# A change to a kernel

A Trainium2 kernel in Tile for eight cores. Each change is traced through the code before it is run; then its result is given, and at the end why.

## The inputs

From the reference program:

~~~python
D_MODEL = 1024
BATCH = 1
SEQ = 1024
DEPTH = 1
HEAD_DIM = 64
N_ATTN_HEADS = 8
N_KV_GROUPS = 2
HEADS_PER_GROUP = N_ATTN_HEADS // N_KV_GROUPS
ATTN_WIDTH = N_ATTN_HEADS * HEAD_DIM
CONV_WIDTH = D_MODEL - ATTN_WIDTH
KV_WIDTH = N_KV_GROUPS * HEAD_DIM
N_BRANCH = 3
CMP_BLOCK = 32
CMP_STRIDE = 16
CMP_HIDDEN = 4 * HEAD_DIM
SEL_BLOCK = 64
SEL_TOPK = 16
WINDOW = 512
Q_BLOCK = 128
CONV_K = 3
D_FF = 4 * D_MODEL
IN_WIDTH = ATTN_WIDTH + 6 * KV_WIDTH + N_BRANCH * N_ATTN_HEADS + 3 * CONV_WIDTH
EPS = 1e-6
NEG = -1e30
FORCE_BONUS = 1e4
kernel_name = "nsa_shortconv_hymba_trunk"
_drawn_inputs = setup_float32
def setup_float32(seed: int = 0) -> dict:
    key = jax.random.key(0)
    ks = jax.random.split(key, 16)
    f32 = jnp.float32
    def nrm(k, shape, scale):
        return jax.random.normal(k, shape, f32) * scale
    return {
        'x': nrm(ks[0], (BATCH, SEQ, D_MODEL), 1.0),
        'g_mix_norm': 1.0 + nrm(ks[1], (DEPTH, D_MODEL), 0.02),
        'w_in': nrm(ks[2], (DEPTH, D_MODEL, IN_WIDTH), D_MODEL ** -0.5),
        'g_q': 1.0 + nrm(ks[3], (DEPTH, HEAD_DIM), 0.02),
        'g_k': 1.0 + nrm(ks[4], (DEPTH, N_BRANCH, HEAD_DIM), 0.02),
        'pe_cmp': nrm(ks[5], (DEPTH, 2, CMP_BLOCK, HEAD_DIM), 0.1),
        'w_cmp1': nrm(ks[6], (DEPTH, 2, CMP_BLOCK * HEAD_DIM, CMP_HIDDEN), (CMP_BLOCK * HEAD_DIM) ** -0.5),
        'b_cmp1': nrm(ks[7], (DEPTH, 2, CMP_HIDDEN), 0.01),
        'w_cmp2': nrm(ks[8], (DEPTH, 2, CMP_HIDDEN, HEAD_DIM), CMP_HIDDEN ** -0.5),
        'b_cmp2': nrm(ks[9], (DEPTH, 2, HEAD_DIM), 0.01),
        'conv_w': nrm(ks[10], (DEPTH, CONV_K, CONV_WIDTH), CONV_K ** -0.5),
        'g_out': 1.0 + nrm(ks[11], (DEPTH, D_MODEL), 0.02),
        'w_o': nrm(ks[12], (DEPTH, D_MODEL, D_MODEL), (2 * DEPTH * D_MODEL) ** -0.5),
        'g_ffn_norm': 1.0 + nrm(ks[13], (DEPTH, D_MODEL), 0.02),
        'w_up': nrm(ks[14], (DEPTH, D_MODEL, D_FF), D_MODEL ** -0.5),
        'w_down': nrm(ks[15], (DEPTH, D_FF, D_MODEL), (2 * DEPTH * D_FF) ** -0.5),
    }
def setup_float32(seed=0):
    import zlib
    import numpy as np
    out = dict(_drawn_inputs(seed))
    spreads = {}
    factors = {'g_mix_norm': 2.831,
     'g_q': 8.0,
     'g_k': 8.0,
     'b_cmp1': 8.0,
     'b_cmp2': 8.0,
     'g_out': 4.544,
     'g_ffn_norm': 4.103}
    for name, (base, spread) in spreads.items():
        noise = np.random.default_rng([zlib.crc32(name.encode()), seed]).standard_normal(out[name].shape)
        drawn = base * np.exp(spread * noise) if base else spread * noise
        out[name] = __import__('jax').numpy.asarray(drawn.astype(out[name].dtype))
    for name, factor in factors.items():
        out[name] = (out[name] * factor).astype(out[name].dtype)
    return out
def setup_inputs():
    return {k: jnp.asarray(v).astype(jnp.bfloat16) for k, v in setup_float32(0).items()}
~~~

## The kernel

This version passes the check below. Parts that the changes do not touch are left out, as marked.

~~~python
import numpy as np
import ml_dtypes
import concourse.bass as bass
from concourse import mybir
from concourse.libnrt import PhysicalAddress
from concourse.replica_groups import get_dma_mask_from_physical, logical_to_physical_core_id
BF = mybir.dt.bfloat16
F16 = mybir.dt.float16
F32 = mybir.dt.float32
AF = mybir.ActivationFunctionType
ALU = mybir.AluOpType
AX = mybir.AxisListType
POOL = mybir.EngineType.Pool
NEG = -1e30
EPS = 1e-6
MS = 128.0
OW = (256, 256, 256, 256)
PB = {"mp": 3, "sp": 2, "o": 2, "cv": 1}
def input_shard_spec():
    return {
        "w_cmp1": (None, "hbm", None, None),
        "pe_cmp": (None, "hbm", None, None),
        "b_cmp1": (None, "hbm", None),
        "w_cmp2": (None, "hbm", None, None),
        "b_cmp2": (None, "hbm", None),
        "conv_w": (None, None, "hbm"),
        "w_up": (None, None, "hbm"),
        "w_down": (None, "hbm", None),
    }
def _tables():
# ... lines 31 to 37 left out
    cf16 = np.concatenate([eye, blk], axis=1).astype(np.float16)
    n = np.arange(128)[:, None]
    t = np.arange(1024)[None, :]
    cm = np.where((16 * n + 31 <= t) & (n < 63), 0.0, NEG).astype(ml_dtypes.bfloat16)
    aug = np.zeros((8, 7, 3136), np.float32)
    flag = np.ones((8, 18, 1), np.float32)
    tt = np.arange(1024)
    ce = 16 * np.arange(64) + 31
    for r in range(8):
        a, s = r // 2, r % 2
        sl = 2.0 ** -(4 * s + a + 1)
        aug[r, 3:5, :1024] = 1.0
        aug[r, 5, :1024] = -sl * 128 * (tt // 128)
        aug[r, 6, :1024] = -sl * (tt % 128)
        for b, (lo, pos) in enumerate(((1024, tt), (2048, tt), (3072, ce))):
            w = len(pos)
            if b < 2:
                aug[r, b, lo : lo + w] = MS
            aug[r, 3, lo : lo + w] = sl * 128 * (pos // 128)
            aug[r, 4, lo : lo + w] = sl * (pos % 128)
            aug[r, 5:7, lo : lo + w] = 1.0
        if a == 0:
            flag[r, :2] = 0.0
    return cbf, cf16, cm, aug.astype(np.float16), flag
def _phys(arm, r):
    node = int(arm) // 128
    return logical_to_physical_core_id(arm.logical - arm.logical % 8 + r, node)
def _peer(arm, r):
    p = _phys(arm, r)
    pa = PhysicalAddress.from_phys(p)
    return dict(pid=pa.pnc, routing_id=pa.rid, dma_engine_mask=get_dma_mask_from_physical(arm.pa.phys, p))
def _masks(arm, src, dests):
    m = {d: get_dma_mask_from_physical(_phys(arm, src), _phys(arm, d)) for d in dests}
    small = min(m.values(), key=lambda v: bin(v).count("1"))
    rest = {v & ~small for v in m.values()} - {0}
    if any(v != small for v in m.values()) and len(rest) == 1:
        m = {d: small if v == small else v & ~small for d, v in m.items()}
    else:
        m = {d: small for d in dests}
    return m
def _fused(cc, arm, r, moves, sem):
    masks = _masks(arm, r, {d for d, _, _ in moves})
    out = []
    for mask in sorted(set(masks.values())):
        pieces = []
        for d, dst, src in moves:
            if masks[d] == mask:
                p = _peer(arm, d)
                to = bass.Dst(dst, rid=p["routing_id"], pnc=p["pid"], write_sem=sem.sem)
                pieces.append(([bass.Src(src)], [to]))
        out.append(bass.RemoteDMATransfer(pieces=pieces, dma_engine_mask=mask))
    cc.remote_dma_fused(out)
def _fused_incs(arm, r, group):
    return sum(bin(_masks(arm, q, group)[r]).count("1") for q in group)
def _incs(arm, senders):
    return sum(bin(get_dma_mask_from_physical(_phys(arm, r), arm.pa.phys)).count("1") for r in senders)
def kernel(tc, ins, outs):
    nc = tc.nc
    groups = [list(range(8))]
    tabs = _tables()
    d_cbf, d_cf16, d_cm, d_aug, d_flag = [
        nc.inline_tensor(t, name=f"tab{i}") for i, t in enumerate(tabs)
    ]
    nc.scalar.preload_act_table_set("natural_log_exp_and_others")
    pid = nc.sync.partition_id()
    pid_a = nc.scalar.partition_id()
    qa = pid // 2
    sh = pid % 2
    def rsqrt(out, in_, scale):
        nc.scalar.activation(out, in_, AF.Ln, bias=eps_t[0 : out.shape[0], :], scale=scale)
        nc.scalar.activation(out, out, AF.Exp, scale=-0.5)
    from contextlib import ExitStack
    with ExitStack() as es:
# ... lines 111 to 113 left out
        def T(shape, dt, name, tag=None):
            return sb.tile(shape, dt, name=name, tag=tag or name)
        def bank(name, tag, shape=(128, 512), dt=F32):
            return ps.tile(list(shape), dt, name=name, tag=tag, bufs=PB[tag])
        xt = T([128, 2, 1024], BF, "xt")
        xh = T([18, 1024], BF, "xh")
        xo = T([128, 1024], BF, "xo")
        wq = T([128, 8, 256], BF, "wq")
        wkk = T([128, 8, 2, 64], BF, "wkk")
        wv = T([128, 8, 140], BF, "wv")
        wc = T([128, 8, 128], BF, "wc")
        wcv = T([128, 8, 3, 256], BF, "wcv", tag="tg_wcv")
        cbf = T([128, 384], BF, "cbf")
        cf = T([128, 256], F16, "cf")
        cm = T([128, 1024], BF, "cm")
        flag = T([18, 1], F32, "flag")
        vecA = T([10, 128], BF, "vecA")
        vecB = T([41, 128], BF, "vecB")
        w1 = T([128, 16, 256], BF, "w1", tag="tg_w1")
        w2 = T([128, 2, 64], BF, "w2")
        wo = T([128, 8, 1024], BF, "wo")
        wup = T([128, 8, 2048], BF, "wup")
        wdn = T([128, 16, 1024], BF, "wdn")
        Qa = T([128, 1024], F16, "Qa")
        Ks = T([128, 1024], F16, "Ks")
        Kw = T([128, 1024], F16, "Kw")
        Kc = T([128, 128], F16, "Kc")
        V = T([128, 8, 2, 65], BF, "V")
        Vc = T([128, 65], BF, "Vc")
        G = T([128, 8, 3], F32, "G")
        cmp_in = T([64, 8, 16], F32, "cmp_in")
        cvT = T([128, 4, 128], BF, "cvT")
        at = T([128, 8, 64], BF, "at")
        h2p = T([128, 8, 128], BF, "h2p")
        prt = T([128, 1024], BF, "prt")
        ogs = [T([128, 8, w], BF, f"og{i}") for i, w in enumerate(OW)]
        eps_t = T([128, 1], F32, "eps")
        nc.vector.memset(eps_t[:], EPS)
        wz = T([128, 512], BF, "wz")
        nc.vector.memset(wz[:], 0.0)
        for t in (Ks, Qa, Kw):
            nc.vector.memset(t[64:128, :], 0.0)
        nc.vector.memset(Kc[:], 0.0)
        for og in ogs[:2]:
            nc.vector.memset(og[:], 0.0)
        ident = cbf[:, 0:128]
        idf = cf[:, 0:128]
        blk = cf[:, 128:256]
        x_d = ins["x"][0]
        wi = ins["w_in"][0].rearrange("(k p) f -> p k f", p=128)
        for t in range(2):
            nc.sync.dma_start(out=xt[:, t, :], in_=x_d[bass.ds(qa * 256 + 128 * t, 128), :])
        nc.sync.dma_start(out=wq[:], in_=wi[:, :, bass.ds(sh * 256, 256)])
        nc.sync.dma_start(out=xh[0:2, :], in_=x_d[bass.ds((qa * 256 + 1022) % 1024, 2), :])
        nc.sync.dma_start(out=xh[2:18, :], in_=x_d[bass.ds((qa * 256 + 256) % 1024, 16), :])
        for i, t in ((0, wkk), (1, wv)):
            for j in range(2):
                dst = wkk[:, :, j, :] if i == 0 else wv[:, :, 64 * j : 64 * j + 64]
                nc.sync.dma_start(out=dst, in_=wi[:, :, bass.ds(sh * 64 + 768 + 128 * (i + 2 * j), 64)])
        nc.sync.dma_start(out=wv[:, :, 128:140], in_=wi[:, :, bass.ds(sh * 12 + 1280, 12)])
        nc.sync.dma_start(out=flag[:], in_=d_flag[bass.ds(pid, 1)].rearrange("o p f -> (o p) f"))
        nc.sync.dma_start(out=wc[:], in_=wi[:, :, bass.ds(sh * 128 + 512, 128)])
        for i in range(2):
            nc.sync.dma_start(out=wcv[:, :, i, :], in_=wi[:, :, bass.ds(sh * 256 + 1304 + 512 * i, 256)])
        nc.scalar.dma_start(out=cbf[:], in_=d_cbf[:, :])
        nc.scalar.dma_start(out=cf[:], in_=d_cf16[:, :])
        aug = d_aug[bass.ds(pid_a, 1)].rearrange("o p f -> (o p) f")
        nc.scalar.dma_start(out=Ks[64:71, :], in_=aug[:, 1024:2048])
        nc.scalar.dma_start(out=Qa[64:71, :], in_=aug[:, 0:1024])
        nc.scalar.dma_start(out=Kw[64:71, :], in_=aug[:, 2048:3072])
        nc.scalar.dma_start(out=Kc[64:71, 0:64], in_=aug[:, 3072:3136])
        def rowA(n, src):
            k = src.shape[0]
            nc.gpsimd.dma_start(out=vecA[n : n + k, 0 : src.shape[1]], in_=src)
        def row(n, src, c0=0):
            k = src.shape[0]
            nc.gpsimd.dma_start(out=vecB[n : n + k, c0 : c0 + src.shape[1]], in_=src)
        rowA(0, ins["g_mix_norm"][0].rearrange("(k p) -> k p", p=128))
        nc.gpsimd.dma_start(
            out=vecA[8:9, :].rearrange("o (u d) -> o u d", u=2),
            in_=ins["g_q"][0:1, :].unsqueeze(1).to_broadcast([1, 2, 64]),
        )
        rowA(9, ins["g_k"][0:1, 1:3, :].rearrange("o b d -> o (b d)"))
        for og in ogs[2:]:
            nc.gpsimd.memset(og[:], 0.0)
        cc = es.enter_context(
            tc.collective(
                replica_groups=groups,
                shared_outs=[
                    t[:] for t in (Qa, Ks, Kw, V, G, cmp_in, cvT, at, h2p, prt, *ogs)
                ],
                sems=7 + 2 * len(OW),
            )
        )
        S_QK, S_V, S_CMP, S_CV, S_AT, S_H2, S_L = cc.sems[:7]
        S_PR = cc.sems[7 : 7 + len(OW)]
        S_OUT = cc.sems[7 + len(OW) :]
        row(25, ins["pe_cmp"][0, 0].rearrange("(i u) d -> i (u d)", u=2))
        row(22, ins["b_cmp1"][0].rearrange("o (j p) -> (o j) p", p=128))
        row(24, ins["b_cmp2"][0])
        row(24, ins["g_k"][0, 0:1, :], 64)
        row(16, ins["conv_w"][0].rearrange("t (j p) -> (t j) p", p=128))
        nc.gpsimd.dma_start(out=w2[:], in_=ins["w_cmp2"][0, 0].rearrange("(j p) d -> p j d", p=128))
        nc.gpsimd.dma_start(
            out=vecB[0:4, :].rearrange("a (s d) -> a s d", s=2),
            in_=ins["g_out"][0][0:512].rearrange("(s a d) -> a s d", s=2, a=4),
        )
        row(4, ins["g_out"][0][512:1024].rearrange("(k p) -> k p", p=128))
        row(8, ins["g_ffn_norm"][0].rearrange("(k p) -> k p", p=128))
        wo_d = ins["w_o"][0]
        wu_d = ins["w_up"][0].rearrange("(k p) f -> p k f", p=128)
        wd_d = ins["w_down"][0].rearrange("(k p) f -> p k f", p=128)
        def load_cmp(src):
            w1_d = ins["w_cmp1"][0, 0].rearrange("(i p) h -> p i h", p=128)
            nc.vector.tensor_copy(wcv[0:1, 0, 2, 0:1], src)
            nc.sync.dma_start(out=wcv[:, :, 2, :], in_=wi[:, :, bass.ds(sh * 256 + 2328, 256)])
            nc.vector.tensor_copy(w1[0:1, 0:16:8, 0:1], src.unsqueeze(1).to_broadcast([1, 2, 1]))
            for i in range(2):
                nc.sync.dma_start(out=w1[:, 8 * i : 8 * i + 8, :], in_=w1_d[:, 8 * i : 8 * i + 8, :])
        def load_wo(src):
            nc.gpsimd.tensor_copy(wo[0:1, 0:8:4, 0:1], src.unsqueeze(1).to_broadcast([1, 2, 1]))
            nc.gpsimd.tensor_copy(wo[64:65, 0, 0:1], src)
            for s in range(2):
                nc.sync.dma_start(
                    out=wo[64 * s : 64 * s + 64, 0:4, :],
                    in_=wo_d[256 * s : 256 * s + 256, :].rearrange("(a d) f -> d a f", d=64),
                )
            nc.sync.dma_start(out=wo[:, 4:8, :], in_=wo_d[512:1024, :].rearrange("(k p) f -> p k f", p=128))
            nc.sync.dma_start(out=xo[:], in_=x_d[bass.ds(pid * 128, 128), :])
        def load_up(eng, src, i0, i1):
            eng.tensor_copy(
                wup[0:1, 0, 256 * i0 : 256 * i1 : 256], src.to_broadcast([1, i1 - i0])
            )
            for i in range(i0, i1):
                nc.sync.dma_start(out=wup[:, :, 256 * i : 256 * i + 256], in_=wu_d[:, :, 256 * i : 256 * i + 256])
        def load_down(src):
            nc.gpsimd.tensor_copy(wdn[0:1, 0:16:2, 0:1], src.unsqueeze(1).to_broadcast([1, 8, 1]))
            for i in range(8):
                nc.sync.dma_start(out=wdn[:, 2 * i : 2 * i + 2, :], in_=wd_d[:, 2 * i : 2 * i + 2, :])
        es.enter_context(tc.manual_schedule())
        def warm(n, cols=512):
            w = bank("warm", "sp")
            for i in range(n):
                nc.tensor.matmul(w[:, 0:cols], wz[:, 0:128], wz[:, 0:cols], start=True, stop=True)
        warm(10)
        vps = bank("vps", "cv", (128, 1024), BF)
        nc.tensor.transpose(vps[:, 0:10], vecA[:], ident[0:10, 0:10])
        warm(9)
        vA = T([128, 10], F32, "vA")
        gq8 = T([128, 1], F32, "gq8")
        ss = T([128, 4], F32, "ss")
        rs = T([128, 3], F32, "rs")
        junk = T([128, 2, 1024], BF, "junk")
        hn = T([128, 2, 1024], F16, "hn", tag="tg_hn")
        hh = T([18, 1024], F16, "hh")
        hT = T([128, 8, 274], F16, "hT")
        vsrc = T([128, 2, 2, 65], BF, "vsrc")
        B = T([128, 3, 272], F16, "B")
        msr = T([128, 128], F16, "msr")
        nc.vector.memset(vsrc[:, :, :, 64:65], 1.0)
        nc.vector.memset(Vc[:, 0:64], 0.0)
        nc.vector.memset(Vc[:, 64:65], 1.0)
        nc.vector.memset(msr[:], 0.0)
        nc.vector.memset(msr[0:1, 0:64], MS)
        nc.gpsimd.memset(B[:], 0.0)
        sts, mhs = [], []
        for c in range(4):
            st = T([128, 2, 2, 2], F32, f"st{c}")
            nc.gpsimd.memset(st[:], -3e38)
            sts.append(st)
            mh = T([128, 2, 3], F16, f"mh{c}")
            nc.gpsimd.memset(mh[:], 0.0)
            mhs.append(mh)
        g_mix = vA[:, 0:8].unsqueeze(2)
        nc.scalar.activation(junk[:, 0, :], xt[:, 0, :], AF.Square, accum_out=ss[:, 0:1])
        nc.scalar.activation(junk[:, 1, 0:512], xt[:, 1, 0:512], AF.Square, accum_out=ss[:, 1:2])
        nc.vector.scalar_tensor_tensor(
            junk[:, 1, 512:1024], xt[:, 1, 512:1024], 1.0, xt[:, 1, 512:1024], ALU.mult, ALU.mult, accum_out=ss[:, 3:4]
        )
        rsqrt(rs[:, 0:1], ss[:, 0:1], 1.0 / 1024)
        nc.vector.tensor_tensor(ss[:, 1:2], ss[:, 1:2], ss[:, 3:4], ALU.add)
        nc.vector.tensor_copy(vA[:], vps[:, 0:10])
        nc.vector.tensor_scalar(gq8[:], vA[:, 8:9], 0.125, None, ALU.mult)
        rsqrt(rs[:, 1:2], ss[:, 1:2], 1.0 / 1024)
        for t in range(2):
            nc.vector.tensor_scalar(hn[:, t, :], xt[:, t, :], rs[:, t : t + 1], None, ALU.mult)
        for t in range(2):
            tpa = bank(f"tpa{t}", "mp", (128, 5, 128), F16)
            tpb = bank(f"tpb{t}", "o", (128, 3, 128), F16)
            for k in range(8):
                tp = tpa[:, k, :] if k < 5 else tpb[:, k - 5, :]
                nc.tensor.transpose(tp, hn[:, t, 128 * k : 128 * k + 128], idf)
            ts = slice(2 + 128 * t, 130 + 128 * t)
            nc.vector.tensor_tensor(hT[:, 0:5, ts], tpa[:], g_mix[:, 0:5].to_broadcast([128, 5, 128]), ALU.mult)
            for k in range(5, 8):
                nc.scalar.activation(hT[:, k, ts], tpb[:, k - 5, :], AF.Copy, scale=vA[:, k : k + 1])
            warm(3)
        QT = T([128, 2, 256], F16, "QT")
        KT = T([128, 256], F16, "KT")
        gsrc = T([128, 4, 2, 3], F32, "gsrc")
        gtmp = T([128, 2, 12], F32, "gtmp")
        vB = T([128, 41], F32, "vB")
        zs = [bank(f"z{m}", t) for m, t in enumerate(("mp", "mp", "sp"))]
        sqs = [wk.tile([128, 256], BF, name="sq", bufs=3) for _ in range(3)]
        rqs = [wk.tile([128, 256], F32, name="rq") for _ in range(3)]
        nrm = [None] * 3
        def proj(m, k0, k1):
            for k in range(k0, k1):
                w = wq[:, k, 128 * m : 128 * m + 128] if m < 2 else wkk[:, k].rearrange("p i d -> p (i d)")
                nc.tensor.matmul(zs[m][:, 0:256], w, hT[:, k, 2:258], start=(k == 0), stop=(k == 7))
        vgb = []
        def vproj(t, k0, k1):
            if t == 0:
                vgb.append(bank("vg", "o"))
            vg = vgb[0]
            for k in range(k0, k1):
                nc.tensor.matmul(
                    vg[:, 256 * t : 256 * t + 140],
                    hT[:, k, 2 + 128 * t : 130 + 128 * t],
                    wv[:, k, :],
                    start=(k == 0),
                    stop=(k == 7),
                )
        def qk_norm(m):
            nrm[m] = bank("nrm", "sp" if m == 2 else "o")
            nc.tensor.matmul(nrm[m][:, 0:256], blk, sqs[m][:], start=True, stop=True)
            rsqrt(rqs[m][:], nrm[m][:, 0:256], 1.0)
            dst, g = (QT[:, m, :], gq8[:]) if m < 2 else (KT[:], vA[:, 9:10])
            nc.vector.scalar_tensor_tensor(dst, zs[m][:, 0:256], g, rqs[m][:], ALU.mult, ALU.mult)
        def square(m):
            nc.scalar.activation(sqs[m][:], zs[m][:, 0:256], AF.Square)
        nc.vector.scalar_tensor_tensor(
            junk[0:18, 0, :], xh[:], 1.0, xh[:], ALU.mult, ALU.mult, accum_out=ss[0:18, 2:3]
        )
        proj(0, 0, 8)
        square(0)
        rsqrt(rs[0:18, 2:3], ss[0:18, 2:3], 1.0 / 1024)
        nc.vector.tensor_tensor(rs[0:18, 2:3], rs[0:18, 2:3], flag[:], ALU.mult)
        nc.vector.tensor_scalar(hh[:], xh[:], rs[0:18, 2:3], None, ALU.mult)
        proj(1, 0, 8)
        square(1)
        qk_norm(0)
        proj(2, 0, 8)
        square(2)
        qk_norm(1)
        vproj(0, 0, 8)
        tph = bank("tph", "mp", (128, 8, 18), F16)
        for k in range(8):
            nc.tensor.transpose(tph[:, k, :], hh[:, 128 * k : 128 * k + 128], idf[0:18, 0:18])
        nc.vector.tensor_tensor(hT[:, :, 258:274], tph[:, :, 2:18], g_mix.to_broadcast([128, 8, 16]), ALU.mult)
        nc.vector.tensor_tensor(hT[:, :, 0:2], tph[:, :, 0:2], g_mix.to_broadcast([128, 8, 2]), ALU.mult)
        qk_norm(2)
        vproj(1, 0, 8)
        vps2 = bank("vps2", "sp", (128, 1024), BF)
        nc.tensor.transpose(vps2[:, 0:41], vecB[:], ident[0:41, 0:41])
        load_cmp(KT[0:1, 0:1])
        vg = vgb[0]
        for t in range(2):
            nc.scalar.activation(
                vsrc[:, t, :, 0:64], vg[:, 256 * t : 256 * t + 128].rearrange("p (b d) -> p b d", b=2), AF.Copy
            )
        vg3 = vg[:].rearrange("p (t c) -> p t c", t=2)
        nc.vector.tensor_scalar(gtmp[:], vg3[:, :, 128:140], -80.0, None, ALU.max)
        nc.scalar.activation(gtmp[:], gtmp[:], AF.Exp, scale=-1.0)
        nc.vector.tensor_copy(vB[:], vps2[:, 0:41])
        nc.vector.tensor_copy(B[:, 2, 0:32].rearrange("p (i u) -> p i u", u=2)[:, :, 0], vB[:, 25:41])
        nc.vector.tensor_scalar(gtmp[:], gtmp[:], 1.0, None, ALU.add)
        nc.vector.reciprocal(
            gsrc[:].rearrange("p h t b -> p t h b"), gtmp[:].rearrange("p t (h b) -> p t h b", b=3)
        )
        cvs = T([128, 2, 2, 128], BF, "cvs")
        zt = {}
        zbank = [None]
        def cv_mm(j, i, h):
            if h == 0:
                zbank[0] = bank("zcv", "mp" if (j, i) == (0, 1) else "cv")
            z = zbank[0]
            for k in range(4 * h, 4 * h + 4):
                nc.tensor.matmul(
                    z[:, 0:258], wcv[:, k, i, 128 * j : 128 * j + 128], hT[:, k, 0:258], start=(k == 0), stop=(k == 7)
                )
            if h == 1:
                t = wk.tile([128, 258], F32, name=f"zt{i}", bufs=1)
                nc.scalar.activation(t[:], z[:, 0:258], AF.Copy)
                zt[i] = t
        def cv_gate():
            nc.gpsimd.tensor_tensor(zt[0][:], zt[1][:], zt[0][:], ALU.mult)
        def cv_post(j):
            ws = []
            for t in range(3):
                wt = wk.tile([128, 256], F32, name=f"cw{t}", bufs=1)
                nc.gpsimd.tensor_scalar(
                    wt[:], zt[0][:, t : t + 256], vB[:, 16 + 2 * t + j : 17 + 2 * t + j], None, ALU.mult
                )
                ws.append(wt)
            nc.gpsimd.tensor_tensor(ws[0][:], ws[0][:], ws[1][:], ALU.add)
            nc.gpsimd.tensor_tensor(ws[0][:], ws[0][:], ws[2][:], ALU.add)
            nc.gpsimd.tensor_tensor(
                cvs[:, :, j, :],
                zt[2][:, 2:258].rearrange("p (s t) -> p s t", s=2),
# ... lines 414 to 416 left out
        CV = [lambda j=j, i=i, h=h: cv_mm(j, i, h) for j in range(2) for i in range(3) for h in range(2)]
        def zc_step():
            zc = bank("zc", "mp")
            for k in range(8):
                nc.tensor.matmul(zc[:, 0:272], wc[:, k, :], hT[:, k, 2:274], start=(k == 0), stop=(k == 7))
            for g in range(2):
                nc.scalar.activation(B[0:64, g, :], zc[64 * g : 64 * g + 64, 0:272], AF.Copy)
                nc.scalar.activation(B[64:128, g, 0:271], zc[64 * g : 64 * g + 64, 1:272], AF.Copy)
        for step in (*CV[0:4], zc_step):
            step()
        for arm in tc.SwitchCoreId([POOL]):
            r = arm.logical % 8
            a, s = r // 2, r % 2
            cs = slice(256 * a, 256 * a + 256)
            mine = [2 * j + s for j in range(4)]
            to = [(a + i) % 4 for i in (1, 2, 3, 0)]
            _fused(
                cc, arm, r,
                [(2 * j + s, Qa[0:64, cs], QT[64 * (j % 2) : 64 * (j % 2) + 64, j // 2, :]) for j in to],
                S_QK,
            )
            _fused(
                cc, arm, r,
                [(2 * j + s, kt[0:64, cs], KT[64 * i : 64 * i + 64, :]) for j in to for i, kt in enumerate((Ks, Kw))],
                S_QK,
            )
            _fused(
                cc, arm, r,
                [(2 * j + s, V[:, 2 * a : 2 * a + 2], vsrc[:]) for j in to]
                + [(2 * j + s, G[:, 2 * a : 2 * a + 2, :], gsrc[:, j]) for j in to],
                S_V,
            )
            cc.wait_inc(S_QK, 2 * _fused_incs(arm, r, mine), acquire=[Ks[:], Kw[:], Qa[:]])
            cc.wait_inc(S_V, _fused_incs(arm, r, mine), acquire=[V[:], G[:]])
        nc.gpsimd.dma_start(out=cm[:], in_=d_cm[:, :])
        hdj = [None]
        y = T([128, 2, 32], F32, "y")
        y2 = T([128, 2, 32], F32, "y2")
        gl = T([128, 2, 32], BF, "gl")
        b1 = T([128, 2], F32, "b1")
        csrc = T([64, 4, 2, 16], F32, "csrc")
        def hd_step(n):
            if n == 0:
                hdj[0] = bank("hd", "o", (128, 2, 3, 16))
            hd = hdj[0]
            j = n // 2
            for i in range(8 * (n % 2), 8 * (n % 2) + 8):
                nc.tensor.matmul(
                    hd[:, j],
                    w1[:, i, 128 * j : 128 * j + 128],
                    B[:, :, 2 * i : 2 * i + 241 : 16],
                    start=(i == 0),
                    stop=(i == 15),
                )
        def gelu1():
            hd = hdj[0]
            nc.vector.tensor_tensor(b1[:], hd[:, :, 2, 0], vB[:, 22:24], ALU.add)
            nc.vector.tensor_tensor(
                y[:],
                hd[:, :, 0:2, :].rearrange("p j g n -> p j (g n)"),
                b1[:].unsqueeze(2).to_broadcast([128, 2, 32]),
                ALU.add,
            )
            nc.vector.tensor_tensor(y2[:], y[:], y[:], ALU.mult)
        def gelu2():
            nc.vector.tensor_scalar(y2[:], y2[:], 0.044715, 1.0, ALU.mult, ALU.add)
            nc.vector.tensor_tensor(y2[:], y2[:], y[:], ALU.mult)
            nc.vector.tensor_scalar(y2[:], y2[:], -1.5957691216057308, 80.0, ALU.mult, ALU.min)
            nc.scalar.activation(y2[:], y2[:], AF.Exp)
        def gelu3():
            nc.vector.tensor_scalar(y2[:], y2[:], 1.0, None, ALU.add)
            nc.vector.reciprocal(y2[:], y2[:])
            nc.vector.tensor_tensor(gl[:], y[:], y2[:], ALU.mult)
        def gelu4():
# ... lines 491 to 493 left out
            nc.vector.tensor_scalar(
                csrc[:],
                cp[0:64, 0:32].rearrange("p (g n) -> p g n", g=2).unsqueeze(1).to_broadcast([64, 4, 2, 16]),
                vB[0:64, 24:25],
                None,
                ALU.add,
            )
            inc = cc.remote_dma_broadcast_einops(
                cmp_in[:],
                csrc[:].rearrange("p a g n -> p (a g) n"),
                remote_sem=S_CMP,
                rearrange="R p S f -> S p R f",
            )
            cc.wait_inc(S_CMP, inc, acquire=[cmp_in[:]])
            load_wo(cmp_in[0:1, 0, 0:1])
        csq = T([128, 4, 128], BF, "csq")
        cg = T([128, 4, 128], BF, "cg")
        def cv_send():
            for arm in tc.SwitchCoreId([POOL]):
                r = arm.logical % 8
                s = r % 2
                for j in (s, 1 - s):
                    cc.remote_dma(cvT[:, 2 * s : 2 * s + 2, :], cvs[:, j], remote_sem=S_CV, **_peer(arm, r - s + j))
                cc.wait_inc(S_CV, _incs(arm, [r, r ^ 1]), acquire=[cvT[:]])
            load_up(nc.gpsimd, cvs[0:1, 0, 1, 0:1], 0, 4)
            nc.gpsimd.tensor_tensor(csq[:], cvT[:], cvT[:], ALU.mult)
            nc.gpsimd.tensor_tensor(
                cg[:], cvT[:], vB[:, 4:8].unsqueeze(2).to_broadcast([128, 4, 128]), ALU.mult
            )
        M_c = cbf[:, 128:256]
# ... lines 524 to 526 left out
        CH = [(6, 7), (4, 5), (2, 3), (0, 1)]
        def qk(out, i, kt, s0, s1, win):
            n = 128 * (s1 - s0)
            masks = []
            if s1 == i + 1:
                masks.append((n - 128, M_c))
            if win and i >= 4 and s0 == i - 4:
                masks.append((0, M_f))
            nc.tensor.matmul(
                out[:, 0:n], Qa[:, 128 * i : 128 * i + 128], kt[:, 128 * s0 : 128 * s1], start=True, stop=not masks
            )
            for mi, (c0, mk) in enumerate(masks):
                nc.tensor.matmul(out[:, c0 : c0 + 128], mk, ident, start=False, stop=(mi == len(masks) - 1))
        def max_units(c):
            units = []
            st = sts[c]
            def both(ti, i):
                n = i + 1
                mp = bank("mp", "mp")
                for b, kt in enumerate((Ks, Kw)):
                    qk(mp[:, 128 * n * b : 128 * n * (b + 1)], i, kt, 0, n, b == 1)
                nc.vector.tensor_reduce(
                    st[:, ti, 0:2, 0],
                    mp[:, 0 : 256 * n].rearrange("p (b k) -> p b k", b=2),
                    axis=AX.X,
                    op=ALU.max,
                )
            def one(ti, i, b, si, s0, s1):
                mp = bank("mp", "mp")
                qk(mp, i, (Ks, Kw)[b], s0, s1, b == 1)
                nc.vector.tensor_reduce(
                    st[:, ti, b, si : si + 1], mp[:, 0 : 128 * (s1 - s0)], axis=AX.X, op=ALU.max
                )
# ... lines 560 to 570 left out
        def max_fin_a(c):
            mx = T([128, 2, 2], F32, f"mx{c}")
            nc.vector.tensor_tensor(mx[:].unsqueeze(3), sts[c][:, :, :, 0:1], sts[c][:, :, :, 1:2], ALU.max)
            nc.vector.tensor_scalar(mhs[c][:, :, 0:2], mx[:], -1.0 / MS, None, ALU.mult)
        def max_fin_b(c):
            t0 = CH[c][0]
            mt = bank("mt", "mp")
            for ti in range(2):
                nc.tensor.matmul(mt[64:67, 128 * ti : 128 * ti + 128], mhs[c][:, ti, :], idf, start=True, stop=True)
            nc.scalar.activation(Qa[64:67, 128 * t0 : 128 * t0 + 256], mt[64:67, 0:256], AF.Copy)
        def exp_steps(c):
# ... lines 582 to 595 left out
            def score(g):
                tot, gs = packs[g]
                sp = bank("sp", "sp")
                P = wk.tile([128, 512], BF, name="P", bufs=4)
                Ps[g] = P
                c0 = 0
                for b, kb, i0, i1 in gs:
# ... lines 603 to 608 left out
                    nc.tensor.matmul(
                        sp[:, c0 : c0 + n],
                        (Ks, Kw)[b][:, 128 * kb : 128 * kb + 128],
                        Qa[:, 128 * i0 : 128 * i1],
                        start=True,
                        stop=not masks,
                    )
                    for mi, (m0, mk) in enumerate(masks):
                        nc.tensor.matmul(
                            sp[:, c0 + m0 : c0 + m0 + 128], ident, mk, start=False, stop=(mi == len(masks) - 1)
                        )
                    c0 += n
                nc.scalar.activation(P[:, 0:tot], sp[:, 0:tot], AF.Exp)
            def pv(g):
                if g == 0:
                    box["o"] = bank("o", "o", (128, 2, 2, 65))
                o = box["o"]
                P = Ps[g]
# ... lines 627 to 638 left out
            def norm():
                o = box["o"]
                rc = T([128, 2, 2], F32, f"rc{c}")
                nc.vector.tensor_scalar(rc[:].unsqueeze(3), o[:, :, :, 64:65], 1e-30, None, ALU.max)
                nc.vector.reciprocal(rc[:], rc[:])
                nc.vector.tensor_tensor(rc[:], rc[:], G[:, t0 : t0 + 2, 1:3].rearrange("p t b -> p b t"), ALU.mult)
                acc = wk.tile([128, 2, 2, 64], F32, name="acc", bufs=3)
                nc.vector.tensor_tensor(
                    acc[:], o[:, :, :, 0:64], rc[:].unsqueeze(3).to_broadcast([128, 2, 2, 64]), ALU.mult
                )
                box["acc"] = acc
            def fin():
                acc = box["acc"]
                nc.vector.tensor_tensor(acc[:, 0], acc[:, 0], ac[:, t0 : t0 + 2, :], ALU.add)
                nc.vector.tensor_tensor(osb[:, t0 : t0 + 2, :], acc[:, 0], acc[:, 1], ALU.add)
            for g in range(len(packs)):
                todo[f"S{c}_{g}"] = lambda g=g: score(g)
# ... lines 656 to 662 left out
        sc = T([128, 8], F32, "sc")
        mhc = T([128, 8], F16, "mhc")
        Qm = T([128, 1024], F16, "Qm", tag="wq")
        nc.gpsimd.memset(Qm[:], 0.0)
        cpx = {}
        def kc1():
            ci = cmp_in[:].rearrange("p (a s) n -> p a s n", s=2)
            nc.scalar.activation(ksq[:].rearrange("p (a n) -> p a n", a=4), ci[:, :, 0, :], AF.Square)
            nc.vector.tensor_copy(vcb[:].rearrange("p (a n) -> p a n", a=4), ci[:, :, 1, :])
            nc.vector.tensor_copy(gk0[:], vB[64:128, 24:25])
        def kc2():
            kcp = bank("kcp", "mp")
            nc.tensor.matmul(kcp[0:64, 0:64], blk[0:64, 0:64], ksq[:], start=True, stop=True)
            rsqrt(kcr[:], kcp[0:64, 0:64], 1.0)
            vcp = bank("vcp", "mp", (128, 1024), BF)
            nc.tensor.transpose(vcp[0:64, 0:64], vcb[:], ident[0:64, 0:64])
            nc.vector.tensor_copy(Vc[0:64, 0:64], vcp[0:64, 0:64])
        def kc3():
            ci = cmp_in[:].rearrange("p (a s) n -> p a s n", s=2)
            nc.vector.scalar_tensor_tensor(
                Kc[0:64, 0:64].rearrange("p (a n) -> p a n", a=4),
                ci[:, :, 0, :],
                gk0[:],
                kcr[:].rearrange("p (a n) -> p a n", a=4),
                ALU.mult,
                ALU.mult,
            )
        def cp1():
            mc = bank("mc", "cv", (128, 8, 64))
            for i in range(8):
                nc.tensor.matmul(mc[:, i, :], Qa[:, 128 * i : 128 * i + 128], Kc[:, 0:64], start=True, stop=False)
                nc.tensor.matmul(
                    mc[:, i, :], cm[:, 128 * i : 128 * i + 128], ident[:, 0:64], start=False, stop=True
                )
            nc.vector.tensor_reduce(sc[:], mc[:], axis=AX.X, op=ALU.max)
            nc.vector.tensor_scalar(mhc[:], sc[:], -8e6, -1.0 / MS, ALU.max, ALU.mult)
        def cp2(h):
            mt = bank("mt2", "mp")
            for i in range(4):
                nc.tensor.matmul(
                    mt[0:1, 128 * i : 128 * i + 128], mhc[:, 4 * h + i : 4 * h + i + 1], idf, start=True, stop=True
                )
            nc.scalar.activation(Qm[0:1, 512 * h : 512 * h + 512], mt[0:1, :], AF.Copy)
        def cp3(h):
            hs = slice(512 * h, 512 * h + 512)
            sp = bank("spc", "mp")
            nc.tensor.matmul(sp[:], Kc[:], Qa[:, hs], start=True, stop=False)
            nc.tensor.matmul(sp[:], ident, cm[:, hs], start=False, stop=False)
            nc.tensor.matmul(sp[:], msr[:], Qm[:, hs], start=False, stop=True)
            P = wk.tile([128, 512], BF, name="Pc", bufs=2)
            nc.scalar.activation(P[:], sp[:], AF.Exp)
            cpx[h] = P
        def cp4(h):
            o = bank("oc", "cv", (128, 4, 65))
            for i in range(4):
                nc.tensor.matmul(o[:, i, :], cpx[h][:, 128 * i : 128 * i + 128], Vc[:], start=True, stop=True)
            rc = T([128, 4], F32, f"rcc{h}")
            nc.vector.tensor_scalar(rc[:].unsqueeze(2), o[:, :, 64:65], 1e-30, None, ALU.max)
            nc.vector.reciprocal(rc[:], rc[:])
            nc.vector.tensor_tensor(rc[:], rc[:], G[:, 4 * h : 4 * h + 4, 0], ALU.mult)
            nc.vector.tensor_tensor(
                ac[:, 4 * h : 4 * h + 4, :], o[:, :, 0:64], rc[:].unsqueeze(2).to_broadcast([128, 4, 64]), ALU.mult
            )
        rco = T([128, 2], F32, "rco")
        x2y = T([128, 2, 1024], F32, "x2y", tag="tg_w1")
        x2, yp = x2y[:, 0], x2y[:, 1]
        def cs_step():
            cs_ps = bank("cs_ps", "cv")
            for k in range(4):
                nc.tensor.matmul(cs_ps[:, 0:1], csq[:, k, :], blk[:, 0:1], start=(k == 0), stop=False)
                nc.tensor.matmul(cs_ps[:, 0:1], csq[:, k, :], blk[:, 64:65], start=False, stop=(k == 3))
            rsqrt(rco[:, 0:1], cs_ps[:, 0:1], 64.0 / 512)
        pcs = {}
        def pc_mm(h):
            pc = bank(f"pc{h}", "mp")
            pcs[h] = pc
            hs = slice(512 * h, 512 * h + 512)
            for k in range(4):
                nc.tensor.matmul(pc[:], cg[:, k, :], wo[:, 4 + k, hs], start=(k == 0), stop=(k == 3))
        def pc_fin(h):
            hs = slice(512 * h, 512 * h + 512)
            nc.vector.scalar_tensor_tensor(x2[:, hs], pcs[h][:], rco[:, 0:1], xo[:, hs], ALU.mult, ALU.add)
        todo = {}
        for c in range(4):
# ... lines 747 to 771 left out
        for name in order.split():
            todo[name]()
        warm(3)
        inc = cc.remote_dma_broadcast_einops(
            at[:], osb[:], remote_sem=S_AT, rearrange="R p S f -> S p R f"
        )
        cc.wait_inc(S_AT, inc, acquire=[at[:]])
        load_up(nc.gpsimd, at[0:1, 0, 0:1], 4, 8)
        junk2 = T([128, 2, 1024], BF, "junk2", tag="junk")
        asum = T([128, 3], F32, "asum")
        nc.scalar.activation(junk2[:, 1, 0:512], at[:].rearrange("p r d -> p (r d)"), AF.Square, accum_out=asum[:, 0:1])
        rsqrt(rco[:, 1:2], asum[:, 0:1], 1.0 / 512)
        aT = T([128, 4, 128], BF, "aT")
        for h, tag in enumerate(("mp", "sp")):
            ap = bank("ap", tag, (128, 2, 128), BF)
            for k in range(2):
                nc.tensor.transpose(
                    ap[:, k, :], at[:, 4 * h + 2 * k : 4 * h + 2 * k + 2, :].rearrange("p r d -> p (r d)"), ident
                )
            nc.vector.tensor_tensor(
# ... lines 792 to 801 left out
        def wo_mm(c):
            po = bank(f"po{c}", ("o", "o", "cv", "mp")[c])
            for k in range(4):
                nc.tensor.matmul(
                    po[:, 0:256], aT[:, k, :], wo[:, k, 256 * c : 256 * c + 256], start=(k == 0), stop=(k == 3)
                )
            pq.append(po)
            hs = slice(256 * c, 256 * c + 256)
            nc.vector.scalar_tensor_tensor(x2b[:, hs], po[:, 0:256], rco[:, 1:2], x2[:, hs], ALU.mult, ALU.add)
        def h2_tp(c):
            for k, tag in ((2 * c, "sp"), (2 * c + 1, "mp")):
                hp = bank("hp", tag, (128, 128), BF)
                nc.tensor.transpose(hp[:], x2b[:, 128 * k : 128 * k + 128], ident)
                if k % 2 == 0:
                    nc.scalar.activation(h2[:, k, :], hp[:], AF.Copy, scale=vB[:, 8 + k : 9 + k])
                else:
                    nc.vector.tensor_scalar(h2[:, k, :], hp[:], vB[:, 8 + k : 9 + k], None, ALU.mult)
# ... lines 819 to 826 left out
        for arm in tc.SwitchCoreId([POOL]):
            r = arm.logical % 8
            cc.remote_dma(h2p[:], h2[:], remote_sem=S_H2, **_peer(arm, r ^ 1))
            cc.wait_inc(S_H2, _incs(arm, [r ^ 1]), acquire=[h2p[:]])
        load_down(h2p[0:1, 0, 0:1])
        for c in range(4):
# ... lines 833 to 841 left out
        for side, src in enumerate((h2, h2p)):
            aa = actb[:, side]
            actT.append(aa)
            for f4 in range(4):
# ... lines 846 to 856 left out
                rl = wk.tile([128, 4, 128], BF, name="rl")
                nc.scalar.activation(rl[:], up[:], AF.Relu)
                nc.vector.tensor_tensor(aa[:, 4 * f4 : 4 * f4 + 4, :], rl[:], rl[:], ALU.mult)
        NC_ = len(OW)
        offs = [sum(OW[:i]) for i in range(NC_)]
        ocs = []
        def down_pair(i):
            cs = slice(offs[i], offs[i] + OW[i])
            dn = bank("dn", "sp")
            for k in range(16):
                nc.tensor.matmul(dn[:, 0 : OW[i]], actT[1][:, k, :], wdn[:, k, cs], start=(k == 0), stop=(k == 15))
            nc.scalar.activation(psrc[:, cs], dn[:, 0 : OW[i]], AF.Copy)
            for arm in tc.SwitchCoreId([POOL]):
                r = arm.logical % 8
                cc.remote_dma(prt[:, cs], psrc[:, cs], remote_sem=S_PR[i], local_sem=S_L, **_peer(arm, r ^ 1))
                cc.wait_inc(S_PR[i], _incs(arm, [r ^ 1]), acquire=[prt[:, cs]])
        def down_own(i):
            cs = slice(offs[i], offs[i] + OW[i])
# ... lines 875 to 882 left out
            for arm in tc.SwitchCoreId([POOL]):
                r = arm.logical % 8
                cc.remote_dma(og[:, r, :], oc[:], remote_sem=S_OUT[i], local_sem=S_L, **_peer(arm, 0))
                if r == 0:
                    cc.wait_inc(S_OUT[i], _incs(arm, range(8)), acquire=[og[:]])
            nc.sync.dma_start(out=outs[0][0][:, cs].rearrange("(r p) f -> p r f", p=128), in_=og[:])
        for step in "P0 P1 O0 P2 O1 P3 O2 O3".split():
            (down_pair if step[0] == "P" else down_own)(int(step[1]))
        for arm in tc.SwitchCoreId([POOL]):
            r = arm.logical % 8
            own = [bin(_peer(arm, d)["dma_engine_mask"]).count("1") for d in (r ^ 1, 0)]
            cc.wait_inc(
                S_L, NC_ * sum(own), acquire_for_writing=[psrc, *(oc[:] for oc in ocs)], block_collective=True
            )
~~~

## The check

Each version is built for the chip and then run in the instruction-level simulator with its race detector on. The run must end, and the outputs must be finite and agree with the reference within bounds. A version can fail by a data race, a semaphore race, a deadlock, NaN or inf, wrong values, a read of memory that it has not written, or a refusal by the build. The simulator fills memory that was never written with NaN and refuses most reads of bytes that still belong to an earlier tile. Tile gives a tile its slot at its first write; tiles of one tag take their slots in the order in which the code first writes them, while other ready work may be reordered; a deadlock over slots is found when the kernel is built.

## Change 1, to the kernel above

~~~diff
--- before.py
+++ after.py
@@ -134,10 +134,8 @@
         wo = T([128, 8, 1024], BF, "wo")
         wup = T([128, 8, 2048], BF, "wup")
         wdn = T([128, 16, 1024], BF, "wdn")
-        Qa = T([128, 1024], F16, "Qa")
-        Ks = T([128, 1024], F16, "Ks")
-        Kw = T([128, 1024], F16, "Kw")
-        Kc = T([128, 128], F16, "Kc")
+        QK = T([128, 3200], F16, "QK")
+        Qa, Ks, Kw, Kc = QK[:, 0:1024], QK[:, 1024:2048], QK[:, 2048:3072], QK[:, 3072:3200]
         V = T([128, 8, 2, 65], BF, "V")
         Vc = T([128, 65], BF, "Vc")
         G = T([128, 8, 3], F32, "G")
@@ -151,11 +149,9 @@
         nc.vector.memset(eps_t[:], EPS)
         wz = T([128, 512], BF, "wz")
         nc.vector.memset(wz[:], 0.0)
-        for t in (Ks, Qa, Kw):
-            nc.vector.memset(t[64:128, :], 0.0)
-        nc.vector.memset(Kc[:], 0.0)
-        for og in ogs[:2]:
-            nc.vector.memset(og[:], 0.0)
+        nc.vector.memset(QK[64:128, :], 0.0)
+        nc.vector.memset(QK[0:64, 3136:3200], 0.0)
+        nc.vector.memset(ogs[0][:], 0.0)
         ident = cbf[:, 0:128]
         idf = cf[:, 0:128]
         blk = cf[:, 128:256]
@@ -177,11 +173,7 @@
             nc.sync.dma_start(out=wcv[:, :, i, :], in_=wi[:, :, bass.ds(sh * 256 + 1304 + 512 * i, 256)])
         nc.scalar.dma_start(out=cbf[:], in_=d_cbf[:, :])
         nc.scalar.dma_start(out=cf[:], in_=d_cf16[:, :])
-        aug = d_aug[bass.ds(pid_a, 1)].rearrange("o p f -> (o p) f")
-        nc.scalar.dma_start(out=Ks[64:71, :], in_=aug[:, 1024:2048])
-        nc.scalar.dma_start(out=Qa[64:71, :], in_=aug[:, 0:1024])
-        nc.scalar.dma_start(out=Kw[64:71, :], in_=aug[:, 2048:3072])
-        nc.scalar.dma_start(out=Kc[64:71, 0:64], in_=aug[:, 3072:3136])
+        nc.scalar.dma_start(out=QK[64:71, 0:3136], in_=d_aug[bass.ds(pid_a, 1)].rearrange("o p f -> (o p) f"))
         def rowA(n, src):
             k = src.shape[0]
             nc.gpsimd.dma_start(out=vecA[n : n + k, 0 : src.shape[1]], in_=src)
@@ -194,13 +186,13 @@
             in_=ins["g_q"][0:1, :].unsqueeze(1).to_broadcast([1, 2, 64]),
         )
         rowA(9, ins["g_k"][0:1, 1:3, :].rearrange("o b d -> o (b d)"))
-        for og in ogs[2:]:
+        for og in ogs[1:]:
             nc.gpsimd.memset(og[:], 0.0)
         cc = es.enter_context(
             tc.collective(
                 replica_groups=groups,
                 shared_outs=[
-                    t[:] for t in (Qa, Ks, Kw, V, G, cmp_in, cvT, at, h2p, prt, *ogs)
+                    t[:] for t in (QK, V, G, cmp_in, cvT, at, h2p, prt, *ogs)
                 ],
                 sems=7 + 2 * len(OW),
             )
@@ -258,10 +250,10 @@
         warm(10)
         vps = bank("vps", "cv", (128, 1024), BF)
         nc.tensor.transpose(vps[:, 0:10], vecA[:], ident[0:10, 0:10])
-        warm(9)
+        warm(4)
         vA = T([128, 10], F32, "vA")
         gq8 = T([128, 1], F32, "gq8")
-        ss = T([128, 4], F32, "ss")
+        ss = T([128, 5], F32, "ss")
         rs = T([128, 3], F32, "rs")
         junk = T([128, 2, 1024], BF, "junk")
         hn = T([128, 2, 1024], F16, "hn", tag="tg_hn")
@@ -270,11 +262,11 @@
         vsrc = T([128, 2, 2, 65], BF, "vsrc")
         B = T([128, 3, 272], F16, "B")
         msr = T([128, 128], F16, "msr")
-        nc.vector.memset(vsrc[:, :, :, 64:65], 1.0)
-        nc.vector.memset(Vc[:, 0:64], 0.0)
-        nc.vector.memset(Vc[:, 64:65], 1.0)
-        nc.vector.memset(msr[:], 0.0)
-        nc.vector.memset(msr[0:1, 0:64], MS)
+        nc.gpsimd.memset(vsrc[:, :, :, 64:65], 1.0)
+        nc.gpsimd.memset(Vc[:, 0:64], 0.0)
+        nc.gpsimd.memset(Vc[:, 64:65], 1.0)
+        nc.gpsimd.memset(msr[:], 0.0)
+        nc.gpsimd.memset(msr[0:1, 0:64], MS)
         nc.gpsimd.memset(B[:], 0.0)
         sts, mhs = [], []
         for c in range(4):
@@ -285,18 +277,33 @@
             nc.gpsimd.memset(mh[:], 0.0)
             mhs.append(mh)
         g_mix = vA[:, 0:8].unsqueeze(2)
-        nc.scalar.activation(junk[:, 0, :], xt[:, 0, :], AF.Square, accum_out=ss[:, 0:1])
-        nc.scalar.activation(junk[:, 1, 0:512], xt[:, 1, 0:512], AF.Square, accum_out=ss[:, 1:2])
-        nc.vector.scalar_tensor_tensor(
-            junk[:, 1, 512:1024], xt[:, 1, 512:1024], 1.0, xt[:, 1, 512:1024], ALU.mult, ALU.mult, accum_out=ss[:, 3:4]
-        )
+        def sq_half(t):
+            nc.scalar.activation(
+                junk[:, t, 0:512], xt[:, t, 0:512], AF.Square, accum_out=ss[:, 2 * t : 2 * t + 1]
+            )
+            nc.vector.scalar_tensor_tensor(
+                junk[:, t, 512:1024],
+                xt[:, t, 512:1024],
+                1.0,
+                xt[:, t, 512:1024],
+                ALU.mult,
+                ALU.mult,
+                accum_out=ss[:, 2 * t + 1 : 2 * t + 2],
+            )
+        def add_half(t):
+            nc.vector.tensor_tensor(ss[:, 2 * t : 2 * t + 1], ss[:, 2 * t : 2 * t + 1], ss[:, 2 * t + 1 : 2 * t + 2], ALU.add)
+        def scale_x(t):
+            nc.vector.tensor_scalar(hn[:, t, :], xt[:, t, :], rs[:, t : t + 1], None, ALU.mult)
+        sq_half(0)
+        add_half(0)
         rsqrt(rs[:, 0:1], ss[:, 0:1], 1.0 / 1024)
-        nc.vector.tensor_tensor(ss[:, 1:2], ss[:, 1:2], ss[:, 3:4], ALU.add)
+        sq_half(1)
+        scale_x(0)
+        add_half(1)
+        rsqrt(rs[:, 1:2], ss[:, 2:3], 1.0 / 1024)
         nc.vector.tensor_copy(vA[:], vps[:, 0:10])
+        scale_x(1)
         nc.vector.tensor_scalar(gq8[:], vA[:, 8:9], 0.125, None, ALU.mult)
-        rsqrt(rs[:, 1:2], ss[:, 1:2], 1.0 / 1024)
-        for t in range(2):
-            nc.vector.tensor_scalar(hn[:, t, :], xt[:, t, :], rs[:, t : t + 1], None, ALU.mult)
         for t in range(2):
             tpa = bank(f"tpa{t}", "mp", (128, 5, 128), F16)
             tpb = bank(f"tpb{t}", "o", (128, 3, 128), F16)
@@ -343,11 +350,11 @@
         def square(m):
             nc.scalar.activation(sqs[m][:], zs[m][:, 0:256], AF.Square)
         nc.vector.scalar_tensor_tensor(
-            junk[0:18, 0, :], xh[:], 1.0, xh[:], ALU.mult, ALU.mult, accum_out=ss[0:18, 2:3]
+            junk[0:18, 0, :], xh[:], 1.0, xh[:], ALU.mult, ALU.mult, accum_out=ss[0:18, 4:5]
         )
         proj(0, 0, 8)
         square(0)
-        rsqrt(rs[0:18, 2:3], ss[0:18, 2:3], 1.0 / 1024)
+        rsqrt(rs[0:18, 2:3], ss[0:18, 4:5], 1.0 / 1024)
         nc.vector.tensor_tensor(rs[0:18, 2:3], rs[0:18, 2:3], flag[:], ALU.mult)
         nc.vector.tensor_scalar(hh[:], xh[:], rs[0:18, 2:3], None, ALU.mult)
         proj(1, 0, 8)
@@ -446,7 +453,7 @@
                 + [(2 * j + s, G[:, 2 * a : 2 * a + 2, :], gsrc[:, j]) for j in to],
                 S_V,
             )
-            cc.wait_inc(S_QK, 2 * _fused_incs(arm, r, mine), acquire=[Ks[:], Kw[:], Qa[:]])
+            cc.wait_inc(S_QK, 2 * _fused_incs(arm, r, mine), acquire=[QK[0:64, 0:3072]])
             cc.wait_inc(S_V, _fused_incs(arm, r, mine), acquire=[V[:], G[:]])
         nc.gpsimd.dma_start(out=cm[:], in_=d_cm[:, :])
         hdj = [None]
@@ -706,7 +713,7 @@
         def cp3(h):
             hs = slice(512 * h, 512 * h + 512)
             sp = bank("spc", "mp")
-            nc.tensor.matmul(sp[:], Kc[:], Qa[:, hs], start=True, stop=False)
+            nc.tensor.matmul(sp[:], Kc, Qa[:, hs], start=True, stop=False)
             nc.tensor.matmul(sp[:], ident, cm[:, hs], start=False, stop=False)
             nc.tensor.matmul(sp[:], msr[:], Qm[:, hs], start=False, stop=True)
             P = wk.tile([128, 512], BF, name="Pc", bufs=2)
~~~

### Trace

1. Hunks in order.
 - `Qa, Ks, Kw, Kc` become column views of one tile `QK` [128, 3200] F16.
 - Memsets become `QK[64:128, :]` and `QK[0:64, 3136:3200]`; VectorE keeps only `ogs[0]`.
 - Four `aug` DMAs become one into `QK[64:71, 0:3136]`.
 - `ogs[1:]` are cleared on GpSimd.
 - `shared_outs` lists `QK` in place of three tiles, so the Kc columns are inside it.
 - `warm(9)` becomes `warm(4)` (tag "sp").
 - `ss` has 5 columns.
 - Memsets of `vsrc`, `Vc`, `msr` move to GpSimd.
 - The sum of squares is split in halves for both `t`; `rs`, `hn`, `vA`, `gq8` are reordered.
 - The halo sum moves to `ss[0:18, 4:5]`.
 - The S_QK wait acquires `QK[0:64, 0:3072]`.
 - `cp3` passes `Kc` without an index.

2. Layout. The views are 0:1024, 1024:2048, 2048:3072 and 3072:3200, so 1024*3 + 128 = 3200 columns, 6400 bytes per partition. The old tiles took 2048*3 + 256 = 6400. Only `ss` grows, by 4 bytes. A view indexed again, as `Qa[0:64, cs]`, has the form already used by `ident[0:10, 0:10]` on `ident = cbf[:, 0:128]`. `Kc` in `cp3` is therefore a [128, 128] operand at column 3072, byte 6144, a legal start for a 2-byte type.

3. Does the single table DMA put each part where its view expects it? `_tables` prints Qa's terms at `aug[r, ..., :1024]`, and `lo` is 1024 for Ks, 2048 for Kw and 3072 for the compressed keys, with w = 64 in the last. Columns 0:3136 of the table therefore match columns 0:3136 of `QK` exactly. The source is [7, 3136] after the rearrange, the destination [7, 3136], both F16, so no cast arises on the scalar queue. Part of `_tables` is left out; the array's shape (8, 7, 3136) is printed. The DMA overlaps the memset of rows 64:128, and Tile tracks that write after write.

4. Are all bytes of `QK` written before a read? Rows 64:128 are cleared over all 3200 columns, then rows 64:71 get the table. Rows 0:64, columns 3136:3200, are cleared. Rows 0:64, columns 0:3072, come from peers: for a receiver 2j+s, senders a = 0, 1, 2, 3 write `cs` = 0:256, 256:512, 512:768, 768:1024 in each of Qa, Ks and Kw. The gap is rows 0:64, columns 3072:3136, which the old `memset(Kc[:])` covered. The printed readers of those bytes are `Kc[:, 0:64]` in `cp1` and `Kc` in `cp3`. Their writer is `kc3`, `Kc[0:64, 0:64].rearrange("p (a n) -> p a n", a=4)`, a full overwrite of 64 columns. The order string that sequences them is left out, but `kc3` had to precede `cp1` for the compressed keys to be right in the passing kernel, and that string is untouched. So the uncleared gap is never read.

5. Does the narrower acquire drop an order? S_QK still gets two fused sends per sender, and the wait value `2 * _fused_incs(arm, r, mine)` is unchanged. The remote destinations are `Qa[0:64, cs]` and `kt[0:64, cs]`, all inside rows 0:64 and columns 0:3072, so the acquired rectangle is exactly the union of what peers write. Every matmul on `Qa[:, ...]` or `kt[:, ...]` spans 128 partitions, overlaps that rectangle, and so follows the wait. Its rows 64:128 follow the local memset and DMA by ordinary tracking.

6. `max_fin_b` writes `Qa[64:67, ...]` on ScalarE after entry to the collective. No peer targets those rows, and the write needs only earlier local writers (memset, DMA) and earlier PE readers of the same columns. `kc3` writes columns 3072:3136, now in a shared tile but also targeted by no peer. Could a peer's data land before the local clears? The peer's target rectangle is rows 0:64, columns 0:3072, which neither memset touches, so even an early landing would not be erased. The Trainium skill does not say how a collective treats local writes to a shared tile; bytes alone give no conflict.

7. `ogs`: the clears of `ogs[1:]` on GpSimd and `ogs[0]` on VectorE all stand before `tc.collective(`, whose shared outputs include every `og`. Peers' writes to core 0 therefore still follow the clears. On other cores the final DMA reads zeros as before.

8. `ss` and `rs` by hand.
 - t = 0: ScalarE puts columns 0:512 in `ss[:, 0]`, VectorE puts 512:1024 in `ss[:, 1]`, `add_half(0)` sums into column 0, and `rsqrt(rs[:, 0:1], ss[:, 0:1])` follows.
 - t = 1: columns 2 and 3 sum into 2, and `rs[:, 1:2]` reads `ss[:, 2:3]`.
 - The halo writes and reads column 4, so it touches no live sum.
 - The `junk` halves are disjoint, and the halo's `junk[0:18, 0, :]` comes later in program order.
 - The in-place add has output equal to its first input, elementwise, with a single column.

9. Can the new order cycle? ScalarE: square 0, Ln, Exp, square 1, Ln, Exp. VectorE: half 0, add 0, half 1, scale 0, add 1, `vA`, scale 1, `gq8`. ScalarE's first Ln needs add 0, whose inputs are half 0 and square 0; scale 0 needs the first Exp; add 1 needs square 1, behind that Exp; scale 1 needs the second Exp, which needs add 1. All arrows point forward. `vA` needs the PE transpose into `vps`, which needs `vecA` and `cbf` only. `gq8` comes after `vA`, as does the `hT` product with `g_mix`. VectorE same-engine reads after writes need semaphores, as the Trainium skill's VectorE page warns; Tile emits them.

10. GpSimd memsets: `vsrc`, `Vc`, `msr` are SBUF tiles, so the no-PSUM rule holds. `msr[0:1, 0:64]` after `msr[:]` is a tracked overlap, and partition 0 belongs to the same Q7 core in both. The `vsrc` column 64 is set before ScalarE's disjoint columns 0:64 and before the send. `Vc[0:64, 0:64]` is overwritten by `kc2` later.

11. `warm(4)` writes its "sp" bank with `start=True` and nothing reads it. The number of `bank` calls per tag is unchanged.

12. Weighing. No step found a fault. The riskiest access is the local write by `kc3` into columns 3072:3136 of the shared `QK`, with the old clear removed; it is closed by the acquire `QK[0:64, 0:3072]` matching the peers' footprint and by `kc3` covering the whole gap. `exp_steps`, `max_units` and `score` use the same names through views. The forecast is that the version passes.

Verdict before the run: it passes the check (chance of passing: 86 in 100).

### Result

The version passed the check.

## Why change 1 passed

A near version read memory that it had not written, or went out of bounds:

~~~text
concourse.bass_interp.WorkerFailure: Worker process crashed during simulation: 1 (exit code 1), 2 (exit code 1), 3 (exit code 1), 4 (exit code 1), 5 (exit code 1), 6 (exit code 1), 7 (exit code 1), 8 (exit code 1)
Worker 1 raised RuntimeError: Attempt to read data for sbuf tensor QK_127 (id: 25) accessed memory that's partially uninitialized
(The other workers' errors are in this exception's `raised`, and on stderr.)
~~~

From that version to this one:

~~~diff
--- before.py
+++ after.py
@@ -151,4 +151,5 @@
         nc.vector.memset(wz[:], 0.0)
         nc.vector.memset(QK[64:128, :], 0.0)
+        nc.vector.memset(QK[0:64, 3136:3200], 0.0)
         nc.vector.memset(ogs[0][:], 0.0)
         ident = cbf[:, 0:128]
~~~

The place most easily broken is the unused half of `Kc`. `Kc` is `QK[:, 3072:3200]`, and `kc3` writes only `Kc[0:64, 0:64]`, that is `QK` columns 3072:3136. Peers write rows 0:64 of columns 0:3072, and the table DMA fills rows 64:71. So rows 0:64 of columns 3136:3200 (64 columns, 128 bytes per partition) have one printed writer: `nc.vector.memset(QK[0:64, 3136:3200], 0.0)`.

`cp3` reads them, because `nc.tensor.matmul(sp[:], Kc, Qa[:, hs], ...)` takes all 128 columns as its stationary operand; `cp1` takes only `Kc[:, 0:64]`. The near version lacks exactly that memset and stopped with `sbuf tensor QK_127` "partially uninitialized". The message names the tensor, not the reader; `cp3` is likely. In the original kernel `nc.vector.memset(Kc[:], 0.0)` protected these bytes.

Rows 0:64 of columns 3072:3136 need no clear, since `kc3` overwrites all 64 columns there before use; rows 64:128 are cleared by `nc.vector.memset(QK[64:128, :], 0.0)`. The rule, an unwritten read can be refused, comes from the message and the stated check; the byte ranges come from the code. The other merges hold: `acquire=[QK[0:64, 0:3072]]` equals the peers' footprint, and the `aug` layout matches the views. Chip behaviour was not run.

The trace in hindsight. Step 4 decided it: it listed the writers that first fill `QK` and noted that rows 0:64, columns 3136:3200 are cleared, so only 3072:3136 stays for `kc3`. Step 4's "never read" holds if it is taken as never read before `kc3` writes it. Step 12 chose the `kc3` columns as the riskiest access; the near run shows the failure lay in the neighbouring 64 columns, whose memset step 4 recorded but did not tie to the full-width `Kc` read in `cp3`. Step 4 also rested on the left-out order string for `kc3` preceding `cp1`; the simulator pass settles that, as it does step 6's doubt about local writes to a shared tile, in the simulator only.

To carry over. When separate tiles become views of one tile and a whole-tile clear is split, list the writers of every column range against the widest operand that reads it, including padding columns that only a full-width matmul touches.
